# Letting the projection matmuls borrow the recurrence's two PSUM banks while no recurrence chain runs

A Trainium2 kernel in Tile, reviewed for correctness before it was run.

## The reference

~~~python
import jax, jax.numpy as jnp
from jax import lax
import numpy as np
D_MODEL = 1024
BATCH = 1
SEQ = 512
DEPTH = 1
CHUNK = 64
N_META = 16
HEAD_DIM = 64
D_RW = D_MODEL // 2
H_RW = D_RW // HEAD_DIM
D_FX = D_MODEL // 2
H_FX = D_FX // HEAD_DIM
LORA_W = 64
LORA_A = 64
LORA_G = 128
D_FF = 4 * D_MODEL
QBLK = 128
C_RW = 3 * D_RW + LORA_W + LORA_A + LORA_G
C_FX = 3 * D_FX + H_FX
C_GATE = 2 * D_MODEL
C_IN = C_RW + C_FX + C_GATE
NORM_EPS = 1e-6
GN_EPS = 64e-5
DECAY_OFFSET = 0.5
kernel_name = "rwkv7_fox_gated_hybrid_trunk"
def rmsnorm(x, g):
    xf = x.astype(jnp.float32)
    y = xf * lax.rsqrt(jnp.mean(xf * xf, axis=-1, keepdims=True) + NORM_EPS)
    return (y * g.astype(jnp.float32)).astype(x.dtype)
def token_shift(f):
    return jnp.pad(f, ((0, 0), (1, 0), (0, 0)))[:, :-1]
def wkv7_scan(r, w, k, v, a, b):
    Bn, Ln, Hn, Nn = r.shape
    s0 = jnp.zeros((Bn, Hn, Nn, Nn), jnp.float32)
    xs = tuple(jnp.moveaxis(t, 1, 0) for t in (r, w, k, v, a, b))
    def step(S, inp):
        rt, wt, kt, vt, at, bt = inp
        sa = jnp.einsum('bhij,bhj->bhi', S, at)
        S = S * wt[:, :, None, :] + sa[..., None] * bt[:, :, None, :] + vt[..., None] * kt[:, :, None, :]
        yt = jnp.einsum('bhij,bhj->bhi', S, rt)
        return S, yt
    _, y = lax.scan(step, s0, xs)
    return jnp.moveaxis(y, 0, 1)
def rwkv7_branch(feat, mu, w0, w_lora_up, a0, a_lora_up, g_lora_up, k_k, k_a, r_k, lnx_g, lnx_b):
    Bn, Ln, _ = feat.shape
    f = feat.astype(jnp.float32)
    f = f + mu * (token_shift(f) - f)
    r, k, v, wd, ad, gd = jnp.split(
        f, [D_RW, 2 * D_RW, 3 * D_RW, 3 * D_RW + LORA_W, 3 * D_RW + LORA_W + LORA_A], axis=-1)
    w_log = -jax.nn.softplus(-(w0 + jnp.tanh(wd) @ w_lora_up)) - DECAY_OFFSET
    decay = jnp.exp(-jnp.exp(w_log))
    a = jax.nn.sigmoid(a0 + ad @ a_lora_up)
    g = jax.nn.sigmoid(gd) @ g_lora_up
    hv = lambda t: t.reshape(Bn, Ln, H_RW, HEAD_DIM)
    kk = hv(k * k_k)
    kk = kk / jnp.maximum(jnp.sqrt(jnp.sum(kk * kk, axis=-1, keepdims=True)), 1e-12)
    k = k * (1.0 + (a - 1.0) * k_a)
    a_h = hv(a)
    y = wkv7_scan(hv(r), hv(decay), hv(k), hv(v), -kk, kk * a_h)
    mean = jnp.mean(y, axis=-1, keepdims=True)
    var = jnp.mean(jnp.square(y - mean), axis=-1, keepdims=True)
    y = (y - mean) * lax.rsqrt(var + GN_EPS)
    y = y.reshape(Bn, Ln, D_RW) * lnx_g + lnx_b
    bonus = jnp.sum(hv(r) * hv(k) * r_k, axis=-1, keepdims=True) * hv(v)
    return (y + bonus.reshape(Bn, Ln, D_RW)) * g
def head_rmsnorm(t, g):
    tf = t.astype(jnp.float32)
    return tf * lax.rsqrt(jnp.mean(tf * tf, axis=-1, keepdims=True) + NORM_EPS) * g
def fox_branch(feat, b_f, q_gain, k_gain):
    Bn, Ln, _ = feat.shape
    q, k, v, fl = jnp.split(feat, [D_FX, 2 * D_FX, 3 * D_FX], axis=-1)
    q = head_rmsnorm(q.reshape(Bn, Ln, H_FX, HEAD_DIM), q_gain)
    k = head_rmsnorm(k.reshape(Bn, Ln, H_FX, HEAD_DIM), k_gain)
    v = v.reshape(Bn, Ln, H_FX, HEAD_DIM)
    log_f = jax.nn.log_sigmoid(fl.astype(jnp.float32) + b_f)
    Lp = -(-Ln // QBLK) * QBLK
    pad = Lp - Ln
    q = jnp.pad(q, ((0, 0), (0, pad), (0, 0), (0, 0)))
    k = jnp.pad(k, ((0, 0), (0, pad), (0, 0), (0, 0)))
    v = jnp.pad(v, ((0, 0), (0, pad), (0, 0), (0, 0)))
    F = jnp.cumsum(jnp.pad(log_f, ((0, 0), (0, pad), (0, 0))), axis=1)
    F = jnp.transpose(F, (0, 2, 1))
    kpos = jnp.arange(Lp)
    scale = HEAD_DIM ** -0.5
    def block(i):
        start = i * QBLK
        qb = lax.dynamic_slice_in_dim(q, start, QBLK, axis=1)
        Fq = lax.dynamic_slice_in_dim(F, start, QBLK, axis=2)
        logits = jnp.einsum('bqhd,bkhd->bhqk', qb, k).astype(jnp.float32) * scale
        logits = logits + (Fq[..., None] - F[:, :, None, :])
        qpos = start + jnp.arange(QBLK)
        mask = kpos[None, :] <= qpos[:, None]
        p = jax.nn.softmax(jnp.where(mask, logits, -jnp.inf), axis=-1)
        return jnp.einsum('bhqk,bkhd->bqhd', p.astype(v.dtype), v)
    out = lax.map(block, jnp.arange(Lp // QBLK))
    out = jnp.moveaxis(out, 0, 1).reshape(Bn, Lp, D_FX)
    return out[:, :Ln]
def setup_inputs(seed: int = 0) -> dict:
    key = jax.random.key(seed)
    ks = jax.random.split(key, 26)
    nrm = lambda k, shape, s: jax.random.normal(k, shape, jnp.float32) * s
    L = DEPTH
    return {
        "x": nrm(ks[0], (BATCH, SEQ, D_MODEL), 1.0),
        "meta": nrm(ks[1], (N_META, D_MODEL), 1.0),
        "norm_mix": 1.0 + nrm(ks[2], (L, D_MODEL), 0.02),
        "w_in": nrm(ks[3], (L, D_MODEL, C_IN), D_MODEL ** -0.5),
        "b_gate": nrm(ks[4], (L, C_GATE), 0.1),
        "b_f": 1.0 + nrm(ks[5], (L, H_FX), 0.5),
        "tm_mu": jax.random.uniform(ks[6], (L, C_RW), jnp.float32),
        "w0": jax.random.uniform(ks[7], (L, D_RW), jnp.float32, -4.0, 1.0),
        "w_lora_up": nrm(ks[8], (L, LORA_W, D_RW), LORA_W ** -0.5),
        "a0": nrm(ks[9], (L, D_RW), 0.1),
        "a_lora_up": nrm(ks[10], (L, LORA_A, D_RW), LORA_A ** -0.5),
        "g_lora_up": nrm(ks[11], (L, LORA_G, D_RW), LORA_G ** -0.5),
        "k_k": 0.85 + nrm(ks[12], (L, D_RW), 0.05),
        "k_a": 1.0 + nrm(ks[13], (L, D_RW), 0.05),
        "r_k": nrm(ks[14], (L, H_RW, HEAD_DIM), 0.1),
        "lnx_g": 1.0 + nrm(ks[15], (L, D_RW), 0.02),
        "lnx_b": nrm(ks[16], (L, D_RW), 0.02),
        "q_gain": 1.0 + nrm(ks[17], (L, HEAD_DIM), 0.02),
        "k_gain": 1.0 + nrm(ks[18], (L, HEAD_DIM), 0.02),
        "w_out_rw": nrm(ks[19], (L, D_RW, D_MODEL), D_RW ** -0.5),
        "w_out_fx": nrm(ks[20], (L, D_FX, D_MODEL), D_FX ** -0.5),
        "w_o": nrm(ks[21], (L, D_MODEL, D_MODEL), D_MODEL ** -0.5),
        "norm_mlp": 1.0 + nrm(ks[22], (L, D_MODEL), 0.02),
        "w_up": nrm(ks[23], (L, D_MODEL, D_FF), D_MODEL ** -0.5),
        "w_down": nrm(ks[24], (L, D_FF, D_MODEL), D_FF ** -0.5),
    }
def reference(x, meta, norm_mix, w_in, b_gate, b_f, tm_mu, w0, w_lora_up, a0, a_lora_up,
              g_lora_up, k_k, k_a, r_k, lnx_g, lnx_b, q_gain, k_gain, w_out_rw, w_out_fx,
              w_o, norm_mlp, w_up, w_down):
    Bn = x.shape[0]
    meta_b = jnp.broadcast_to(meta.astype(x.dtype)[None], (Bn, N_META, D_MODEL))
    h = jnp.concatenate([meta_b, x], axis=1)
    for l in range(DEPTH):
        u = rmsnorm(h, norm_mix[l])
        proj = u @ w_in[l]
        feat_rw = proj[..., :C_RW]
        feat_fx = proj[..., C_RW:C_RW + C_FX]
        gates = jax.nn.sigmoid((proj[..., C_RW + C_FX:] + b_gate[l]).astype(jnp.float32))
        y_rw = rwkv7_branch(feat_rw, tm_mu[l], w0[l], w_lora_up[l], a0[l], a_lora_up[l],
                            g_lora_up[l], k_k[l], k_a[l], r_k[l], lnx_g[l], lnx_b[l])
        y_fx = fox_branch(feat_fx, b_f[l], q_gain[l], k_gain[l])
        merged = gates[..., :D_MODEL] * (y_rw @ w_out_rw[l]) + gates[..., D_MODEL:] * (y_fx @ w_out_fx[l])
        h = h + (merged @ w_o[l]).astype(h.dtype)
        z = rmsnorm(h, norm_mlp[l])
        h = h + (jnp.square(jax.nn.relu(z @ w_up[l])) @ w_down[l]).astype(h.dtype)
    return h[:, N_META:]
_drawn_inputs = setup_inputs
def setup_inputs(seed=0):
    import zlib
    import numpy as np
    out = dict(_drawn_inputs(seed))
    spreads = {}
    factors = {'norm_mix': 3.954,
     'b_gate': 3.612,
     'a0': 4.921,
     'k_k': 64.0,
     'k_a': 3.592,
     'lnx_g': 186.686,
     'lnx_b': 196.254,
     'q_gain': 38.164,
     'k_gain': 38.022,
     'norm_mlp': 12.945}
    for name, (base, spread) in spreads.items():
        noise = np.random.default_rng([zlib.crc32(name.encode()), seed]).standard_normal(out[name].shape)
        drawn = base * np.exp(spread * noise) if base else spread * noise
        out[name] = __import__('jax').numpy.asarray(drawn.astype(out[name].dtype))
    for name, factor in factors.items():
        out[name] = (out[name] * factor).astype(out[name].dtype)
    return out
~~~

## The kernel before

This version passed the check below.

Parts that the change does not touch are left out, as marked.

~~~python
import bisect
import math
from contextlib import ExitStack, nullcontext
import concourse.bass as bass
import concourse.tile as tile
from concourse import mybir
from concourse._compat import with_exitstack
F32 = mybir.dt.float32
F32R = mybir.dt.float32r
BF16 = mybir.dt.bfloat16
I32 = mybir.dt.int32
AF = mybir.ActivationFunctionType
ALU = mybir.AluOpType
AX = mybir.AxisListType
PSUM = bass.MemoryType.PSUM
DRAM = bass.MemoryType.DRAM
T = 528
NM = 16
S = 512
TP = 576
PADT = TP - T
NCH = 9
HT = T // 2
KB = 8
CDEC = math.exp(-0.5)
SLICES = (4, 4, 4, 4)
FIRST = (0, 4, 8, 12)
C_MU = 0
C_W0 = 14
C_A0 = 18
C_KK = 22
C_KA = 26
C_RK = 30
C_LG = 34
C_LB = 38
C_QG = 42
C_KG = 43
C_BG = 44
C_BF = 60
C_GN = 61
C_FL = 69
N_PAR = C_FL + 64
B_LORA = 0
B_GD = 1
B_PAIR = 2
B_GATE = 2 + 24
# ... lines 47 to 50 left out
class Clock:
    SLACK = 0.15
    HOP = 0.15
    RATE = {"DVE": (0.18, 1.06e-3), "Activation": (0.25, 0.85e-3), "Pool": (0.30, 2.1e-3)}
    def __init__(self, nc):
# ... lines 56 to 59 left out
        self.urgent = False
        self.spans, self.w, self.r, self.free, self.rings = {}, {}, {}, {}, {}
    def last(self, name):
        return max(self.w.get(name, 0.0), self.r.get(name, 0.0))
    def ring(self, tag, n, bufs):
        ring = self.rings.get(tag, [])
        return max([self.last(ring[j]) for j in range(len(ring) - bufs, len(ring) - bufs + n) if 0 <= j < len(ring)] + [0.0])
    def ready(self, *aps):
        return max([self.w.get(a.tensor.name, 0.0) for a in aps] + [0.0])
    def book(self, eng, at, cost):
# ... lines 70 to 76 left out
    def read(self):
        new = self.nc.cur_bb.bb.instructions[self.seen:]
        self.seen += len(new)
        for x in new:
            outs = [o.bass_ap for o in x.outs if hasattr(o, "bass_ap")]
            ins = [o.bass_ap for o in x.ins if hasattr(o, "bass_ap")]
            if not outs:
                continue
            for o in outs:
                t = o.tensor
                if hasattr(t, "cap_key") and t.name not in self.free:
                    ring, n = self.rings.setdefault(str(t.cap_key).rsplit("_", 2)[0], []), t.tag_meta.bufs
                    self.free[t.name] = self.last(ring[-n]) if len(ring) >= n else 0.0
                    ring.append(t.name)
            names = [a.tensor.name for a in ins]
            out = outs[0].tensor.name
            eng = str(x.engine).split(".")[-1]
            def cols(a):
                return math.prod(n for _, n in a.ap[1:])
            deps = max([self.w.get(n, 0.0) for n in names] + [self.free.get(out, 0.0)])
            if eng == "PE":
                n = max(cols(outs[0]), 64)
                big = tuple(x.tile_size) == (128, 128)
                if ins[0].dtype == F32R:
                    cost = n / 2400 + 0.013
                else:
                    cost = n / 600 if big else n / 1200
                if self.form != tuple(x.tile_size):
                    self.form = tuple(x.tile_size)
                    cost += 0.1
                self.pe = end = max(self.pe, deps) + cost
            else:
                size = max([cols(a) for a in outs + (ins if "Reduce" in str(x.opcode) else [])])
                if eng in self.RATE:
                    fixed, per = self.RATE[eng]
                    end = self.book(eng, max(deps, self.last(out)), fixed + per * size) + fixed + per * size
                else:
                    cost = 0.3 + size * 128 * 4 / 2.0e5
                    end = self.book("DMA", max(deps, self.last(out)), cost) + cost + 2.0
# ... lines 116 to 121 left out
class Turns:
    ROOM = {0: 0.0, 1: 0.8, 2: 1.5, 3: 1.5, 4: 2.5, 8: 0.5}
# ... lines 124 to 129 left out
    def run(self):
        ck = self.clock
        while self.streams:
            times = []
            for s in self.streams:
                w = s[3]
                times.append(0.0 if w is None else (0.0 if w.done else math.inf) if isinstance(w, Event) else w())
            at = next((i for i, t in enumerate(times) if t + self.ROOM[self.streams[i][0]] <= ck.pe + ck.SLACK), None)
            if at is None:
                at = min(range(len(times)), key=lambda i: times[i])
                assert times[at] < math.inf, "no stream can go on"
                ck.pe = max(ck.pe, times[at])
            s = self.streams[at]
            ck.urgent = 0 <= s[0] < 2
            with self.tc.high_priority() if ck.urgent else nullcontext():
                try:
                    s[3] = next(s[2])
                except StopIteration:
                    self.streams = [x for x in self.streams if x is not s]
            ck.read()
@with_exitstack
def kernel_body(ctx, tc, ht, x, win, par, cst, gain, lora, wout, wo, wup, wdn, out, dbg=None):
# ... lines 152 to 155 left out
    V, G, A = nc.vector, nc.gpsimd, nc.scalar
# ... lines 157 to 159 left out
    cp = ctx.enter_context(tc.tile_pool(name="cp", bufs=1))
    wp = ctx.enter_context(tc.tile_pool(name="wp", bufs=2))
    dr = ctx.enter_context(tc.tile_pool(name="dr", bufs=1, space=DRAM))
    cs = cp.tile([128, 576], F32, name="cs")
    pr = cp.tile([128, N_PAR], F32, name="pr")
    ident, ones_blk, tmask, cmask = (cs[:, 128 * i:128 * i + 128] for i in range(4))
    mask16 = cs[:, 512:]
    pr1 = cp.tile([128, 14], F32, name="pr1")
    prh = cp.tile([128, 4, 4], F32, name="prh")
    qg8 = cp.tile([128, 1], F32, name="qg8")
    eps = cp.tile([128, 1], F32, name="eps")
    smask = cp.tile([128, NCH, 64], BF16, name="smask")
    def rsqrt(x, pool, tag, shape, iters=3):
        y = pool.tile(shape, F32, name=tag + "y", tag=tag + "y")
        w = pool.tile(shape, F32, name=tag + "w", tag=tag + "w")
# ... lines 175 to 183 left out
    def load_h(src, low, tag, bufs):
        raw = wp.tile([128, 512], F32, name=tag + "raw", bufs=bufs[0])
        nc.sync.dma_start(raw, src)
        hi = wp.tile([128, 512], F32R, name=tag + "hi", bufs=bufs[1])
        lo = wp.tile([128, 512], F32R, name=tag + "lo", bufs=bufs[2])
# ... lines 189 to 195 left out
    def after(ins, prev):
        tc.add_manual_dep(ins.ins, prev.ins.name, mybir.DependencyInfo(mybir.DependencyClass.NoSync, mybir.DependencyReason.DATA),
# ... lines 198 to 203 left out
    def pinned(prev):
        if table["tanh"] or table["pin"] is None:
            p = nc.scalar.preload_act_table_set("natural_log_exp_and_others")
            after(p, prev)
# ... lines 208 to 210 left out
        return table["pin"]
    def split(hi, lo, x):
        A.copy(hi, x)
        V.tensor_tensor(lo, x, hi.bitcast(F32), ALU.subtract)
    def passes(w, x):
        return ((w[0], x[0]), (w[0], x[1]), (w[1], x[0]))
    yp = ctx.enter_context(tc.tile_pool(name="yp", bufs=1))
    gates_d = [dr.tile([128, S], F32, name=f"gd{i}") for i in range(16)]
    quarters = [[wdn[i][256 * c:256 * c + 256] for c in range(8)] for i in range(4)]
    with ExitStack() as st:
        up = st.enter_context(tc.tile_pool(name="up", bufs=1))
        ps = st.enter_context(tc.tile_pool(name="ps", bufs=2, space=PSUM))
        def ppj(name="ppj"):
            return ps.tile([128, 512], F32, name=name, tag="pj", bufs=2)
        def psm(name="psm"):
            return ps.tile([128, 512], F32, name=name, tag="sm", bufs=4)
        uhi = up.tile([128, KB, T], F32R, name="uhi")
        ulo = up.tile([128, KB, T], F32R, name="ulo")
        U = (uhi, ulo)
        def proj(blk, evac, parts=((0, HT), (HT, T)), w=None):
            w = w or load_w(win[blk], (G, V))
            for a0, a1 in parts:
                po = ppj("pj")[:, :a1 - a0]
                n = 0
                for k in range(KB):
                    for a, b in passes(wk(w, k), U):
                        mm(po, a, b[:, k, a0:a1], start=n == 0, stop=n == 23)
                        n += 1
                evac(po, slice(a0, a1))
        SEQ = ((NM, T),)
        rp = st.enter_context(tc.tile_pool(name="rp", bufs=1))
        def tshift(blk, dst):
            tm = rp.tile([128, 1 + T], F32, name="tm")
            V.memset(tm[:, 0:1], 0.0)
            def evac(po, sl):
# ... lines 246 to 250 left out
        lhi = up.tile([128, 2, T], F32R, name="lhi")
        llo = up.tile([128, 2, T], F32R, name="llo")
        fF = rp.tile([8, T], F32, name="fF", tag="lc")
        fF_d = dr.tile([8, T], F32, name="fF_d")
        f0 = rp.tile([8, T], F32, name="f0", tag="tha")
        f1 = rp.tile([8, T], F32, name="f1", tag="sq")
        lfs = [rp.tile([128, TP], F32, name=f"lf{i}", tag=("okk", "orr")[i]) for i in range(2)]
        lf, gf = (x[:, :T] for x in lfs)
        with tc.tile_pool(name="xp", bufs=2) as xp:
            ones = xp.tile([128, 128], F32, name="ones", bufs=1)
            V.memset(ones, 1.0)
            xt = [yp.tile([128, KB, HT], F32, name=f"xt{t}", tag=("y_rw", "y_fx")[t]) for t in range(2)]
# ... lines 263 to 270 left out
            wf = [xp.tile([128, 64], F32R, name=f"wf{i}", bufs=1) for i in range(2)]
            split(wf[0], wf[1], pr[:, C_FL:])
            rss = []
            for t in range(2):
                tk = slice(HT * t, HT * t + HT)
                for c in range(4):
                    sq = xp.tile([128, 2, HT], F32, name="sq", bufs=3)
# ... lines 278 to 292 left out
                rs = xp.tile([128, HT], F32, name="rs")
# ... lines 294 to 307 left out
            act(f1, f1, AF.Ln, bias=1.0)
            V.scalar_tensor_tensor(f1, f0, 0.0, f1, ALU.min, ALU.subtract)
            V.memset(f0, 1.0)
            V.tensor_tensor_scan(fF, f0, f1, 0.0, ALU.mult, ALU.subtract)
# ... lines 312 to 325 left out
        y_rw = yp.tile([128, 4, S], F32, name="y_rw")
        y_fx = yp.tile([128, 4, S], F32, name="y_fx")
# ... lines 328 to 333 left out
        G.memset(smask[:, :, 0:1], 0.0)
        act(gf, gf, AF.Tanh, scale=0.5)
        V.tensor_scalar(gf, gf, 0.5, 0.5, ALU.mult, ALU.add)
        split(lhi[:, B_GD, :], llo[:, B_GD, :], gf)
        fp = st.enter_context(tc.tile_pool(name="fp", bufs=1))
        Tt = rp.tile([128, 2, NCH, 64], F32, name="Tt")
        G.memset(Tt, 0.0)
        ck = Clock(nc)
        turns = Turns(tc, ck)
        hss = [slice(0, 64), slice(64, 128)]
        def banks(n):
            return ck.ring("sm", n, 4)
        jobs = []
        asked = [0]
        def ask(rank, blk, begin, parts=((0, HT), (HT, T)), need=None):
            ev = Event()
            jobs.append((rank, asked[0], blk, begin, parts, ev, need))
            jobs.sort(key=lambda j: j[:2])
            asked[0] += 1
            return ev
        def fetch(job):
            raws = []
            for j in range(2):
                raw = wp.tile([128, 512], F32, name="wraw", bufs=4)
                nc.sync.dma_start(raw, win[job[2]][:, 512 * j:512 * j + 512])
# ... lines 359 to 361 left out
        def convert(job, raws):
            low = V if len(converted) < 2 else G
            converted.append(job)
            w = []
            for raw in raws:
                hi = wp.tile([128, 512], F32R, name="whi", bufs=4)
                lo = wp.tile([128, 512], F32R, name="wlo", bufs=4)
# ... lines 369 to 372 left out
        def projections(total):
            fetched, done = None, 0
            while done < total:
                if fetched is None:
                    yield lambda: 0.0 if jobs else math.inf
                    fetched = fetch(jobs.pop(0))
                cur = convert(*fetched)
                fetched = fetch(jobs.pop(0)) if jobs else None
                while cur is not None:
                    (_, _, _, begin, parts, ev, need), w = cur
                    nxt = convert(*fetched) if fetched else None
                    fetched = fetch(jobs.pop(0)) if jobs else None
                    if need is not None:
                        yield need
                    evac = begin()
                    for a0, a1 in parts:
                        po = None
                        n = 0
                        for k in range(KB):
                            if k % 2 == 0 or a1 - a0 > 300:
                                yield lambda f=po is None: max(ck.ready(*w[k // 4]), ck.ring("pj", 1, 2) if f else 0.0)
                            if po is None:
                                po = ppj("pj")[:, :a1 - a0]
                            for a, b in passes(wk(w, k), U):
                                mm(po, a, b[:, k, a0:a1], start=n == 0, stop=n == 23)
                                n += 1
                        evac(po, slice(a0, a1))
                    ev.done = True
                    done += 1
                    cur = nxt
        def gate_job(i):
            def begin():
                def evac(po, sl):
                    gt = wp.tile([128, S], F32, name="gt", tag="wraw", bufs=4)
                    act(gt, po, AF.Identity, bias=pr[:, C_BG + i:C_BG + i + 1])
# ... lines 408 to 413 left out
        def fox_features():
            for p in range(4):
# ... lines 416 to 418 left out
                def ask_normed(blk, parts, name):
                    d = {}
                    def begin():
                        c0 = parts[0][0]
                        d["f"] = f = fp.tile([128, T - c0], F32, name=name, bufs=2)
                        d["sq"] = sq = fp.tile([128, T], F32, name="fsq", tag="fsq", bufs=2)
# ... lines 425 to 430 left out
                def normed(d, parts, gcol):
                    yield d["in"]
                    f, sq = d["f"], d["sq"]
                    yield lambda: max(ck.ready(sq), banks(len(parts)))
                    pin = None
                    for a0, a1 in parts:
                        pq = psm("pssq")[:, :a1 - a0]
                        for hs in hss:
                            mm(pq[hs], ones_blk[hs, hs], sq[hs, a0:a1], start=True, stop=True)
                        pin = pin or pinned(d["s"])
                        after(act(sq[:, a0:a1], pq, AF.Ln, bias=eps, scale=1.0 / 64), pin)
                    c0 = parts[0][0]
                    act(sq[:, c0:], sq[:, c0:], AF.Exp, scale=-0.5)
# ... lines 444 to 447 left out
                def begin():
                    d["v"] = fp.tile([128, T], F32, name="vf", tag="fsq", bufs=2)
# ... lines 450 to 454 left out
                vf = d["v"]
                yield lambda: max(ck.ready(vf), banks(2))
                vt = fp.tile([128, 4, 128], F32, name="vt", bufs=2)
                vm = fp.tile([48, 128], F32, name="vm", bufs=2)
# ... lines 459 to 468 left out
        def attention():
            for p in range(4):
# ... lines 471 to 473 left out
                for e in range(2):
                    nF = fp.tile([128, T], F32, name=f"nF{e}")
                    nc.sync.dma_start(nF, fF_d[2 * p + e:2 * p + e + 1, :].to_broadcast([128, T]))
                    along.append(nF)
                def scored(i):
                    n = NM + 128 * (i + 1)
                    parts = [(0, n)] if n <= 512 else [(0, n - 256), (n - 256, n)]
                    yield lambda: max(ck.ready(q, k), banks(2 * len(parts)))
                    scs = [[], []]
                    for a, b in parts:
# ... lines 484 to 488 left out
                    for e in range(2):
                        pe = fp.tile([128, T], F32, name="pe", bufs=2)
                        nm = fp.tile([128, 2], F32, name="nm", bufs=3)
                        least = 3e38
                        for x, (sc, a, b) in enumerate(scs[e]):
                            if b == n:
                                V.tensor_tensor(sc[:, b - a - 128:], sc[:, b - a - 128:], cmask, ALU.add)
                            V.tensor_tensor_reduce(pe[:, a:b], sc, along[e][:, a:b], -1.0, least, ALU.add, ALU.min, nm[:, x:x + 1])
                            least = nm[:, x:x + 1]
                        rsum = fp.tile([128, 1], F32, name="rsum", bufs=3)
# ... lines 499 to 503 left out
                def turned(i, pes):
                    pTs = []
                    pTm = fp.tile([48, 128], F32, name="pTm")
                    for e in range(2):
                        pe, m = pes[e], slice(32 * e, 32 * e + 16)
                        yield lambda: max(ck.ready(pe), banks(1 + i // 3))
                        pt = psm("ppt")
                        ptm = pt[:16, 384:] if i < 3 else psm("ppm")[:16, :128]
                        nc.tensor.transpose(ptm, pe[:, :NM], ident)
                        for j in range(i + 1):
                            nc.tensor.transpose(pt[:, 128 * j:128 * j + 128], pe[:, NM + 128 * j:NM + 128 * j + 128], ident)
                        pT = fp.tile([128, 4, 128], F32, name="pT", bufs=2)
# ... lines 516 to 519 left out
                def mixed(i, pTs):
                    yield lambda: max(ck.ready(vt, vm, *pTs[0], *pTs[1]), banks(1))
                    py = psm("py")[:, :128]
                    for e, hs in enumerate(hss):
                        mm(py[hs], vm[32 * e:32 * e + 16, hs], pTs[e][1], start=True, stop=False)
                    for j in range(i + 1):
                        for e, hs in enumerate(hss):
                            mm(py[hs], vt[:, j, hs], pTs[e][0][:, j, :], start=False, stop=j == i)
                    A.copy(y_fx[:, p, 128 * i:128 * i + 128], py)
                pes = yield from scored(0)
                for i in range(4):
# ... lines 531 to 540 left out
        def load_lora(p, part, bufs):
            raw = rp.tile([128, 128], F32, name="lraw", tag="yT")
            nc.sync.dma_start(raw, lora[p][:, 128 * part:128 * part + 128])
            lw = [wp.tile([128, 128], F32R, name=f"lw{part}{i}", bufs=bufs) for i in range(2)]
# ... lines 545 to 547 left out
        class Pair:
# ... lines 549 to 552 left out
            def ask_block(self, name, i, bufs=1, need=None):
                def begin():
                    t = rp.tile([128, TP], F32, name=name, bufs=bufs)
# ... lines 556 to 563 left out
            def decay(self):
                p = self.p
                lw = load_lora(p, 0, 1)
                self.sg = sg = rp.tile([128, TP], F32, name="sg")
                self.tha = rp.tile([128, TP], F32, name="tha")
                dst = [pad(sg), pad(self.tha)]
                for a0, a1 in ((0, HT), (HT, T)):
                    yield lambda: max(ck.ready(*lw), banks(2))
                    pos = [psm("pup")[:, :HT] for i in range(2)]
                    for n, (wi, xi) in enumerate(((0, 0), (0, 1), (1, 0))):
                        for po, hs in zip(pos, hss):
                            mm(po, lw[wi][hs], (lhi, llo)[xi][hs, 0, a0:a1], start=n == 0, stop=n == 2)
                    for i in range(2):
                        tanh(dst[i][:, a0:a1], pos[i], bias=prh[:, i, p:p + 1], scale=0.5)
                V.tensor_scalar(dst[0], dst[0], 0.5, 0.5, ALU.mult, ALU.add)
                self.lc = lc = rp.tile([128, TP], F32, name="lc")
                V.tensor_tensor_scan(lc, smask.rearrange("p a b -> p (a b)"), sg, 0.0, ALU.mult, ALU.add)
                self.P = P = rp.tile([128, NCH, 64], F32, name="P")
                act(P.rearrange("p a b -> p (a b)"), lc, AF.Exp, scale=-CDEC)
                act(lc, lc, AF.Exp, scale=CDEC)
                self.pend = rp.tile([128, NCH], F32, name="pend", bufs=4)
                V.tensor_copy(self.pend, P[:, :, 63])
            def keys(self):
                p = self.p
                okr, thr, kp, pinv = self.okk[:, PADT:], self.tha[:, PADT:], self.sg, v9(self.lc)
                self.sq = sq = rp.tile([128, TP], F32, name="sq")
# ... lines 590 to 603 left out
                self.BK = BK = rp.tile([128, NCH, 3, 64], F32, name="BK", tag="BK")
# ... lines 605 to 608 left out
            def rows(self):
                kkn, r3, P = v9(self.okk), v9(self.orr), self.P
                self.L = []
                for e, hs in enumerate(hss):
                    l1 = rp.tile([128, NCH, 128], F32, name=f"L{e}", bufs=2)
# ... lines 614 to 618 left out
                self.dg = dg = rp.tile([128, NCH, 64], F32, name="dg")
                for hs in hss:
                    G.tensor_tensor(dg[hs], bc(ident[hs, hs], 1, NCH), P[hs, :, 63:64].to_broadcast([64, NCH, 64]), ALU.mult)
            def bonus(self):
                rkb = rp.tile([128, 128], F32, name="rkb", tag="yT")
                V.tensor_scalar(rkb, ones_blk, self.col(C_RK), None, ALU.mult)
                yield lambda: max(ck.ready(rkb, self.sq), banks(1))
                bp = psm("pbn")
                for hs in hss:
                    mm(bp[hs], rkb[hs, hs], self.sq[hs, :S], start=True, stop=True)
                self.bv = bv = rp.tile([128, S], F32, name="bv", bufs=2)
                V.tensor_tensor(bv, bp, self.ov[:, 64:], ALU.mult)
                act(bv, bv, AF.Identity, bias=self.col(C_LB))
            def scores(self):
                BK, L = self.BK, self.L
                self.Bm = Bm = rp.tile([128, NCH, 128], F32, name="Bm", bufs=2)
                for c0 in range(0, NCH, 3):
                    yield lambda: max(ck.ready(BK, *L) if c0 == 0 else 0.0, banks(2))
                    sps = [psm("psr").rearrange("p (a b) -> p a b", b=128) for e in range(2)]
                    for j in range(3):
# ... lines 639 to 644 left out
            def keys_turned(self):
                BK, dg = self.BK, self.dg
                self.bkT = bkT = rp.tile([128, 2, NCH, 64], F32, name="bkT", bufs=2)
                for c0 in range(0, NCH, 3):
                    yield lambda: max(ck.ready(BK, dg), banks(2))
                    pbs = [v9(psm("pbt")) for e in range(2)]
                    for c in range(c0, c0 + 3):
# ... lines 652 to 655 left out
        def inverse(g, Bms, late):
            n2 = 2 * NCH
            low = [(slice(64 * e, 64 * e + 32), slice(64 * e + 32, 64 * e + 64)) for e in range(2)]
            Ain = rp.tile([128, 32, 32], F32, name="Ain", tag="Ain")
            G.memset(Ain[:, :, n2:], 0.0)
            AX_ = rp.tile([128, 2, 1152], F32, name="AX", tag="BK")
# ... lines 662 to 677 left out
            tmp = rp.tile([128, 256], F32, name="tmp", tag="yT")
# ... lines 679 to 683 left out
            TT = rp.tile([128, 32, 32], F32, name="TT", tag="Ain")
# ... lines 685 to 700 left out
            for b0 in range(0, n2, 6):
                yield lambda: max(ck.ready(Dn), banks(1))
                p1 = six("pw", b0, lambda n: Bms[n // NCH][:, n % NCH, :64], lambda n: Dn[:, n, :])
                V.tensor_tensor(W2[:, b0:b0 + 6, :], p1, bc(mask16, 1, 6), ALU.mult)
            for b0 in range(0, n2, 6):
                yield lambda: max(ck.ready(W2), banks(2))
                p1 = six("pw", b0, lambda n: Tt2[:, n, :], lambda n: W2[:, n, :])
                p2 = six("pw", b0, lambda n: W2[:, n, :], lambda n: Tt2[:, n, :])
                V.tensor_tensor(Dn[:, b0:b0 + 6, :], Dn[:, b0:b0 + 6, :], p1, ALU.add)
                V.tensor_tensor(Tt2[:, b0:b0 + 6, :], Tt2[:, b0:b0 + 6, :], p2, ALU.add)
            W = rp.tile([128, n2, 32], F32, name="W", tag="orr")
            late()
            yield lambda: max(ck.ready(Dn, Tt2), banks(2))
            pws = [psm("pw")[:, :NCH * 32].rearrange("p (a b) -> p a b", b=32) for pr_ in range(2)]
            for pr_ in range(2):
# ... lines 716 to 718 left out
                for r0, r1 in low:
                    A.copy(W[r1, NCH * pr_:NCH * pr_ + NCH], pws[pr_][r1])
            yield lambda: max(ck.ready(W), banks(2))
            pws = [psm("pw2")[:, :NCH * 32].rearrange("p (a b) -> p a b", b=32) for pr_ in range(2)]
            for pr_ in range(2):
# ... lines 724 to 728 left out
        def chain(g, prs):
            y = y_rw[:, 2 * g:2 * g + 2, :].rearrange("p a (b c) -> p a b c", c=64)
            lws = [load_lora(2 * g + pr_, 1, 2) for pr_ in range(2)]
            def ppy(name):
                return ps.tile([128, 512], F32, name=name, tag="py", bufs=1)
            def new_uv(c):
                uv = rp.tile([128, 2, 2, 2, 64], F32, name="uv", bufs=2)
# ... lines 736 to 740 left out
                return uv
            yield lambda: ck.ready(Tt, prs[1].bkT)
            uv = new_uv(0)
            for e, hs in enumerate(hss):
                V.memset(uv[hs, 1, e, :, :], 0.0)
            for c in range(NCH):
                yield lambda: ck.ready(uv)
                ch = ps.tile([128, 512], F32, name="pch", tag="ch", bufs=1)[:, :384].rearrange("p (a b c) -> p a b c", b=2, c=64)
                for pr_ in range(2):
                    for e, hs in enumerate(hss):
                        mm(ch[hs, 0, pr_, :], prs[pr_].L[e][:, c, :64], uv[:, 1, e, pr_, :], start=True, stop=True)
                Rs = rp.tile([128, 2, 64], F32, name="Rs")
                V.tensor_copy(Rs, ch[:, 0])
                yield lambda: ck.ready(Rs)
                for pr_ in range(2):
                    for hs in hss:
                        mm(ch[hs, 1, pr_, :], Tt[hs, pr_, c, :], Rs[hs, pr_], start=True, stop=True)
                for e, hs in enumerate(hss):
                    V.tensor_copy(uv[hs, 0, e], ch[hs, 1])
                if c < NCH - 1:
                    nxt = new_uv(c + 1)
                    if c == NCH - 2:
                        values_read[g].done = True
                    SP = rp.tile([128, 2, 64], F32, name="SP")
                    for e, hs in enumerate(hss):
                        for pr_ in range(2):
                            act(SP[hs, pr_], uv[hs, 1, e, pr_], AF.Copy, scale=prs[pr_].pend[hs, c:c + 1])
                yield lambda: max(ck.ready(uv), ck.ring("py", 1, 1))
                if c < NCH - 1:
                    for pr_ in range(2):
                        for e, hs in enumerate(hss):
                            mm(ch[hs, 2, pr_, :], prs[pr_].bkT[:, e, c, :], uv[:, 0, e, pr_, :], start=True, stop=True)
                    for e, hs in enumerate(hss):
                        V.tensor_tensor(nxt[hs, 1, e], ch[hs, 2], SP[hs], ALU.add)
                if c > 0:
                    py = v9(ppy("pyy"))
                    for pr_ in range(2):
                        for e, hs in enumerate(hss):
                            mm(py[hs, pr_, :], prs[pr_].L[e][:, c, 64:128], uv[:, 1, e, pr_, :], start=pr_ == 0, stop=False)
                    for pr_ in range(2):
                        for e, hs in enumerate(hss):
                            mm(py[hs, pr_, :], prs[pr_].Bm[hs, c, 64:128], uv[hs, 0, e, pr_, :], start=False, stop=pr_ == 1)
                    A.copy(y[:, :, c - 1, :], py[:, :2, :])
                if c in (4, 8):
                    turns.add(4, group_norm(g, y[:, :, c - 4:c, :], c - 4, prs, lws))
                if c < NCH - 1:
                    uv = nxt
            chained[g].done = True
        def group_norm(g, y, c0, prs, lws):
            st1 = rp.tile([128, 2, 4], F32, name="st1")
            V.tensor_reduce(st1, y, AX.X, ALU.add)
            V.tensor_scalar(st1, st1, 1.0 / 64, None, ALU.mult)
            V.tensor_tensor(y, y, bc(st1, 3, 64), ALU.subtract)
            ysq = rp.tile([128, 2, 4, 64], F32, name="ysq", tag="Ain")
            act(ysq, y, AF.Square)
            st2 = rp.tile([128, 2, 4], F32, name="st2")
            V.tensor_reduce(st2, ysq, AX.X, ALU.add)
            V.tensor_scalar(st2, st2, 1.0 / 64, 64e-5, ALU.mult, ALU.add)
            rs = rsqrt(st2, rp, "rsg", [128, 2, 4])
            V.tensor_tensor(y, y, bc(rs, 3, 64), ALU.mult)
            for pr_ in range(2):
                p = 2 * g + pr_
                yield lambda: max(ck.ready(y_rw), banks(2))
                yT = rp.tile([128, 4, 64], F32, name="yT", bufs=1)
                pt = psm("pyt").rearrange("p (a b) -> p a b", b=128)
# ... lines 806 to 819 left out
        def recurrent():
# ... lines 821 to 824 left out
            for g in range(2):
                prs = pairs[2 * g:2 * g + 2]
                for j, q in enumerate(prs):
# ... lines 828 to 836 left out
                    q.rows()
                    done.done = True
                    yield from q.scores()
                    if j == 0:
                        yield from prs[1].decay()
                    yield from q.keys_turned()
                    yield q.v_in
                    if j == 0 and g > 0:
                        yield normalised[0][1]
                    yield from q.bonus()
                yield from inverse(g, [q.Bm for q in prs], (lambda: pairs[2].ask_keys(inverted[0])) if g == 0 else lambda: None)
                inverted[g].done = True
                turns.add(0, chain(g, prs))
                if g == 0:
                    pairs[2].ask_values(values_read[0])
                    yield from pairs[2].decay()
            yield normalised[1][1]
        turns.add(1, recurrent())
        turns.add(2, attention())
        turns.add(3, fox_features())
        turns.add(8, projections(24 + 16))
        for i in range(16):
            ask(9, B_GATE + i, gate_job(i), SEQ)
        with tc.manual_schedule(engines={mybir.EngineType.PE}):
            turns.run()
        dump("y_rw", y_rw.rearrange("p a b -> p (a b)"))
        dump("y_fx", y_fx.rearrange("p a b -> p (a b)"))
    hp = ctx.enter_context(tc.tile_pool(name="hp", bufs=1))
    hres = hp.tile([128, 4, 1024], F32, name="hres")
    yhi = hp.tile([128, KB, S], F32R, name="yhi", tag="zhi")
    ylo = hp.tile([128, KB, S], F32R, name="ylo", tag="zlo")
    ps = ctx.enter_context(tc.tile_pool(name="ps2", bufs=4, space=PSUM))
    def ppo():
        return ps.tile([128, 512], F32, name="po")
    def ppd():
        return ps.tile([128, 512], F32, name="pd")
    with ExitStack() as st:
        mp = st.enter_context(tc.tile_pool(name="mp", bufs=1))
# ... lines 875 to 877 left out
        mhi = mp.tile([128, KB, S], F32R, name="mhi")
        mlo = mp.tile([128, KB, S], F32R, name="mlo")
        table["pin"] = None
        for m in range(KB):
            w = load_w(wout[m])
            pp = []
            for br in range(2):
                g = mp.tile([128, S], F32, name=f"gl{br}", bufs=2)
# ... lines 886 to 898 left out
        M = (mhi, mlo)
        wohi = mp.tile([128, KB, 512], F32R, name="wohi")
        wolo = mp.tile([128, KB, 512], F32R, name="wolo")
        gB = mp.tile([128, 1024], F32, name="gB2")
# ... lines 903 to 905 left out
        zhi = hp.tile([128, KB, S], F32R, name="zhi", tag="zhi")
        zlo = hp.tile([128, KB, S], F32R, name="zlo", tag="zlo")
        pin = pinned(merged)
        early = []
        for j in range(2):
            we = yp.tile([128, 2, 2, 512], F32R, name=f"we{j}", tag=("y_rw", "y_fx")[j])
            for x in range(2):
                raw = wp.tile([128, 512], F32, name="wraw", bufs=4)
# ... lines 914 to 917 left out
        for b2 in range(4):
            w = load_w(wo[0, b2])
            for i, b1 in [(i, b1) for b1 in range(2) for i in range(4)] if b2 < 3 else [(i, b1) for i in range(4) for b1 in range(2)]:
                k = 2 * b2 + b1
                for n, (a, b) in enumerate(passes(M, w[b1])):
                    mm(pd[i], a[:, k, 128 * i:128 * i + 128], b, start=k == 0 and n == 0, stop=k == 7 and n == 2)
        for k in range(KB):
            raw = wp.tile([128, 512], F32, name="wraw", bufs=4)
            nc.sync.dma_start(raw, wo[1, k // 2][:, 512 * (k % 2):512 * (k % 2) + 512])
            split(wohi[:, k, :], wolo[:, k, :], raw)
        ssb = mp.tile([128, 4], F32, name="ssb")
        for i in range(4):
            hr = hres[:, i, :512]
            V.tensor_tensor(hr, hr, pd[i], ALU.add)
            xt = mp.tile([128, 1024], F32, name="xt2", bufs=2)
            act(xt[:, :512], hr, AF.Square, accum_out=ssb[:, i:i + 1])
            V.tensor_scalar(ssb[:, i:i + 1], ssb[:, i:i + 1], 1.0 / 1024, 1e-6, ALU.mult, ALU.add)
        for i in range(4):
# ... lines 936 to 943 left out
            xt = mp.tile([128, 1024], F32, name="xt2", bufs=2)
            ss = mp.tile([128, 1], F32, name="ss2", bufs=2)
# ... lines 946 to 959 left out
    Z = (zhi, zlo)
    with ExitStack() as st:
        dp = st.enter_context(tc.tile_pool(name="dp", bufs=1))
# ... lines 963 to 968 left out
        def up_evac(po, out):
            r = dp.tile([128, 512], F32, name="r", bufs=2)
# ... lines 971 to 984 left out
        FACTORS = (A11, B11), (A12, B21), (A22, T4), (S2, T2), (S3, T3), (S1, T1), (S4, B22)
        AHEAD = 2
        line = [(right, p0, j) for p0, n_pairs in zip(FIRST, SLICES) for _, right in FACTORS for j in range(n_pairs)]
        ready = []
        sums = {}
        def quarter(right, pair, pool=dp, name="traw", bufs=3):
            raw = pool.tile([128, 512], F32, name=name, bufs=bufs)
            nc.sync.dma_start(raw, quarters[right][pair // 2][128 * (pair % 2):128 * (pair % 2) + 128])
            return raw
        def factor_sums(p0, j):
            pair = p0 + j
            b11, b12, b22, b21 = (quarter(x, pair) for x in (B11, B12, B22, B21))
            for x, c, d in (T1, b11, b12), (T3, b12, b22), (T2, T1, b22), (T4, T2, b21):
                t = dp.tile([128, 512], F32, name=f"t{x}{j}")
                G.tensor_tensor(t, sums[c, pair] if c in (T1, T2) else c, d, ALU.add)
                sums[x, pair] = t
        def right_factor(right, pair):
            return sums[right, pair] if (right, pair) in sums else quarter(right, pair, wp, "wraw", 4)
        def fill(n):
            while line and len(ready) < n:
                right, p, j = line.pop(0)
                raw = right_factor(right, p + j)
                hi = wp.tile([128, 512], F32R, name="whi", bufs=4)
                lo = wp.tile([128, 512], F32R, name="wlo", bufs=4)
                split(hi, lo, raw)
                ready.append((hi, lo))
        hr = [[hres[:, 2 * a:2 * a + 2, 512 * b:512 * b + 512] for b in range(2)] for a in range(2)]
        v1, v5 = (dp.tile([128, 2, 512], F32, name=name) for name in ("v1", "v5"))
# ... lines 1013 to 1016 left out
        for p0, n_pairs in zip(FIRST, SLICES):
            fhi = dp.tile([128, max(SLICES), 7, 256], F32R, name="fhi")
            flo = dp.tile([128, max(SLICES), 7, 256], F32R, name="flo")
# ... lines 1020 to 1026 left out
            for n, b_ in enumerate(blocks):
                if held:
                    w, po = held.pop(0)
                    up_part(w, po, 256, 512)
                else:
                    w = load_w(wup[b_])
                    po = ppo()
# ... lines 1034 to 1036 left out
                if n % 2 == 0:
                    R = yp.tile([128, 8, 256], F32, name="R", tag=("y_rw", "y_fx")[n // 2 % 2])
                    up_evac(po, R[:, 0:8:7, :])
                else:
                    up_evac(po, R[:, 1:3, :])
                    left_factors(fhi, flo, n // 2, R)
# ... lines 1043 to 1106 left out
            added(0, 1, S4, ALU.subtract, last)
def host_layout(x, meta, norm_mix, w_in, b_gate, b_f, tm_mu, w0, w_lora_up, a0, a_lora_up, g_lora_up, k_k, k_a, r_k,
                lnx_g, lnx_b, q_gain, k_gain, w_out_rw, w_out_fx, w_o, norm_mlp, w_up, w_down):
    import numpy as np
# ... lines 1111 to 1157 left out
def kernel(**inputs):
# ... lines 1159 to 1164 left out
    for name, a in packed.items():
        a = np.ascontiguousarray(a)
        arrays[f"in_{name}"] = a
        args.append(nc.dram_tensor(f"in_{name}", a.shape, mybir.dt.from_np(a.dtype), kind="ExternalInput").ap())
    out = nc.dram_tensor("out_0", (S, 1024), F32, kind="ExternalOutput").ap()
# ... lines 1170 to 1174 left out
~~~

## The change

The input projections had only the two "pj" PSUM banks, so a new accumulation group often had to wait for an older one to be evacuated. The banks tagged "ch" and "py" belong to the recurrence chain and are idle until a chain starts. The change spreads the four opening groups over all four banks. Later, `block_bank` picks the bank that the clock model says is free earliest, offering "ch" and "py" only while the counter `chains` is zero.

~~~diff
--- before.py
+++ after.py
@@ -219,19 +219,20 @@
     quarters = [[wdn[i][256 * c:256 * c + 256] for c in range(8)] for i in range(4)]
     with ExitStack() as st:
         up = st.enter_context(tc.tile_pool(name="up", bufs=1))
         ps = st.enter_context(tc.tile_pool(name="ps", bufs=2, space=PSUM))
-        def ppj(name="ppj"):
-            return ps.tile([128, 512], F32, name=name, tag="pj", bufs=2)
+        opening = ["pj", "pj", "ch", "py"]
+        def ppj(tag):
+            return ps.tile([128, 512], F32, name="pj", tag=tag, bufs=2 if tag == "pj" else 1)
         def psm(name="psm"):
             return ps.tile([128, 512], F32, name=name, tag="sm", bufs=4)
         uhi = up.tile([128, KB, T], F32R, name="uhi")
         ulo = up.tile([128, KB, T], F32R, name="ulo")
         U = (uhi, ulo)
         def proj(blk, evac, parts=((0, HT), (HT, T)), w=None):
             w = w or load_w(win[blk], (G, V))
             for a0, a1 in parts:
-                po = ppj("pj")[:, :a1 - a0]
+                po = ppj(opening.pop(0))[:, :a1 - a0]
                 n = 0
                 for k in range(KB):
                     for a, b in passes(wk(w, k), U):
                         mm(po, a, b[:, k, a0:a1], start=n == 0, stop=n == 23)
@@ -342,8 +343,14 @@
         turns = Turns(tc, ck)
         hss = [slice(0, 64), slice(64, 128)]
         def banks(n):
             return ck.ring("sm", n, 4)
+        chains = [0]
+        def block_bank():
+            free = [(ck.ring("pj", 1, 2), 0, "pj")]
+            if not chains[0]:
+                free += [(ck.ring(tag, 1, 1), 1, tag) for tag in ("ch", "py")]
+            return min(free)
         jobs = []
         asked = [0]
         def ask(rank, blk, begin, parts=((0, HT), (HT, T)), need=None):
             ev = Event()
@@ -389,11 +396,11 @@
                         po = None
                         n = 0
                         for k in range(KB):
                             if k % 2 == 0 or a1 - a0 > 300:
-                                yield lambda f=po is None: max(ck.ready(*w[k // 4]), ck.ring("pj", 1, 2) if f else 0.0)
+                                yield lambda f=po is None: max(ck.ready(*w[k // 4]), block_bank()[0] if f else 0.0)
                             if po is None:
-                                po = ppj("pj")[:, :a1 - a0]
+                                po = ppj(block_bank()[2])[:, :a1 - a0]
                             for a, b in passes(wk(w, k), U):
                                 mm(po, a, b[:, k, a0:a1], start=n == 0, stop=n == 23)
                                 n += 1
                         evac(po, slice(a0, a1))
@@ -785,8 +792,9 @@
                     turns.add(4, group_norm(g, y[:, :, c - 4:c, :], c - 4, prs, lws))
                 if c < NCH - 1:
                     uv = nxt
             chained[g].done = True
+            chains[0] -= 1
         def group_norm(g, y, c0, prs, lws):
             st1 = rp.tile([128, 2, 4], F32, name="st1")
             V.tensor_reduce(st1, y, AX.X, ALU.add)
             V.tensor_scalar(st1, st1, 1.0 / 64, None, ALU.mult)
@@ -845,8 +853,9 @@
                         yield normalised[0][1]
                     yield from q.bonus()
                 yield from inverse(g, [q.Bm for q in prs], (lambda: pairs[2].ask_keys(inverted[0])) if g == 0 else lambda: None)
                 inverted[g].done = True
+                chains[0] += 1
                 turns.add(0, chain(g, prs))
                 if g == 0:
                     pairs[2].ask_values(values_read[0])
                     yield from pairs[2].decay()
~~~

## The check

The check is the build for the chip, then a run in the instruction-level simulator with its race detector on. The run must end, and the outputs must be finite and agree with the reference within bounds. The ways it can end:

A. it passes
B. a data race: two accesses to the same memory (SBUF, PSUM or DRAM) that nothing orders, a PSUM bank conflict among them
C. a semaphore race: a wait that different increments can meet, or an increment or clear that is not ordered with a wait and can change what the wait sees
D. deadlock or hang: instructions wait on each other for ever, whether the build finds the cycle, the simulator stops, or the run times out
E. NaN or inf turns up in an output or on the way
F. wrong values: finite, but they differ from the reference by more than the check allows
G. a read of memory that was never written or still holds another tile's data, or an access out of bounds
H. the build refuses the kernel: no space, an operand or instruction that the hardware rules do not allow, or a check of the builder such as low-precision accumulation
I. the chip stops the program with an error

## The review, before the run

**PSUM space.** "sm" has 4 banks, "pj" 2, "ch" 1 and "py" 1, which makes eight of 2 KiB. The new `ppj` keeps the shape and the per-tag `bufs`, so nothing grows. The Trainium skill's PSUM page gives eight banks per partition, so the budget is exactly full, as before.

**Opening list.** `opening` holds four tags. The blocks before the turns are `B_LORA` and `B_GD`, with two parts each, so four pops match. The remaining 24 + 16 blocks go through `projections`. A left-out call of `ppj` without an argument would break the build, but none is visible.

**Accumulation flags.** Each group owns a whole bank, with `start=n == 0` and `stop=n == 23`. No two open groups share a bank, so has_written bits are not cleared under another group. Numerics are unchanged.

**Clock keys.** "pj" and "py" were already looked up with `ck.ring`, and "ch" follows the same form. An empty ring gives 0.0. `min(free)` compares tuples whose second and third fields break ties. After the first rotation it acts as least recently used, so about half of the groups opened without a chain land on "ch" or "py".

**Chain overlap.** The second group's preparation waits on `yield normalised[0][1]`, so chain 0 has emitted its last step before chain 1 is added. The counter stays at 0 or 1.

**Handover from projection to chain: the place of least trust.** A projection group is not atomic. It yields inside its k loop: `if k % 2 == 0 or a1 - a0 > 300`. A 264-column part runs in four turns and a 512-column part in eight. The bank is picked at the first turn and the evacuation `evac(po, ...)` is emitted after the last.

`chains[0] += 1` stops new groups from taking "ch" or "py". It does nothing about a group already open there. `turns.add(0, chain(g, prs))` follows at once with rank 0.

The chain waits for `ck.ready(Tt, prs[1].bkT)` and then for `ck.ready(uv)`, and next first-writes its tile with `tag="ch", bufs=1`. Neither wait asks whether a projection still holds the bank. The later `ck.ring("py", 1, 1)` does not help either. `ring` returns the last access recorded so far, which for a half-done group is its latest matmul. `new_uv` is partly hidden and may use "py" even earlier.

PE order is fixed by `tc.manual_schedule(engines={mybir.EngineType.PE})`. Suppose the chain's first "ch" matmul precedes the rest of an open group on "ch". It then waits for the slot. The slot waits for the evacuation, which waits for the group's later matmuls, and those stand behind the chain's matmul in the PE stream. That is a cycle over a one-slot tag, which the build reports.

Rough timing from the clock's own costs:
- A turn of a 264-column part is 6 × (264/2400 + 0.013) ≈ 0.74 µs.
- A turn of a 512-column part is 3 × 0.226 ≈ 0.68 µs.
- Evacuating `Tt` and preparing `uv` take perhaps 2 to 3 µs, so about three or four filler turns, fewer if attention takes some.
- A gate group with five or more turns left does not finish in that time.

There are two chain starts, and projection work is likely still queued at both. At each, an open group sits on a borrowed bank roughly 40% of the time. Whether it bites depends on the exact interleaving, but no line excludes it. A safe form would refuse these tags well before the chain is added, or make the chain wait until a borrowed group has been evacuated.

**Handover from chain to projection.** The chain emits its last "py" copy before `chains[0] -= 1`, so a later borrower only waits on earlier PE work. This is safe.

**Races and stale reads.** Tile orders slot reuse and same-bank accesses, and every element read by `evac` is written by its group. No new path for a race or NaN was found.

A 0.38, B 0.01, C 0.01, D 0.54, E 0.01, F 0.01, G 0.01, H 0.03, I 0.00

Forecast: D.

## The result

The version deadlocked.

~~~text
DeadlockException: Deadlock detected!
Tile ov_2762 (needed by I-2763, InstMemset from kernel.py::546) is waiting for a slot of tag 'ov' (without tag= or offset=, a tile's tag is its name) of pool 'rp' (bufs=2); all of that tag's slots are held by ov_1091, ov_687.
Tile nF0_3103 (needed by I-3104, InstDMACopy from kernel.py::483) is waiting for a slot of tag 'nF0' (without tag= or offset=, a tile's tag is its name) of pool 'fp' (bufs=1); all of that tag's slots are held by nF0_1474.
Tile nF1_3105 (needed by I-3106, InstDMACopy from kernel.py::483) is waiting for a slot of tag 'nF1' (without tag= or offset=, a tile's tag is its name) of pool 'fp' (bufs=1); all of that tag's slots are held by nF1_1476.
Tile okk_3054 (needed by I-3055, InstMemset from kernel.py::546) is waiting for a slot of tag 'okk' (without tag= or offset=, a tile's tag is its name) of pool 'rp' (bufs=1); all of that tag's slots are held by okk_2422.
Tile sg_2934 (needed by I-2936, InstMemset from kernel.py::546) is waiting for a slot of tag 'sg' (without tag= or offset=, a tile's tag is its name) of pool 'rp' (bufs=1); all of that tag's slots are held by sg_1988.
Tile tha_2935 (needed by I-2937, InstMemset from kernel.py::546) is waiting for a slot of tag 'tha' (without tag= or offset=, a tile's tag is its name) of pool 'rp' (bufs=1); all of that tag's slots are held by tha_1989.
Tile tm_2575 (needed by I-2576, InstMemset from kernel.py::245) is waiting for a slot of tag 'tm' (without tag= or offset=, a tile's tag is its name) of pool 'rp' (bufs=1); all of that tag's slots are held by tm_2424.
Tile whi_2105 (needed by I-2107, InstTensorCopy from kernel.py::376) is waiting for a slot of tag 'whi' (without tag= or offset=, a tile's tag is its name) of pool 'wp' (bufs=4); all of that tag's slots are held by whi_1577, whi_1737, whi_1741, whi_2101.
Tile orr_3189 (needed by I-3190, InstMemset from kernel.py::546) is waiting for a slot of tag 'orr' (without tag= or offset=, a tile's tag is its name) of pool 'rp' (bufs=1); all of that tag's slots are held by orr_2573.
Tile pch_2062 (needed by I-2063, InstMatmult from kernel.py::758) is waiting for a slot of tag 'ch' of pool 'ps' (bufs=1); all of that tag's slots are held by pj_1918.
If the tiles on a line above must be live at the same time, raise bufs= for their tag or give some of them another tag.
  line 1179, in kernel: with tile.TileContext(nc) as tc:
~~~

## The repair

A later version passed the same check. Against the failing version:

~~~diff
--- before.py
+++ after.py
@@ -338,19 +338,19 @@
         split(lhi[:, B_GD, :], llo[:, B_GD, :], gf)
         fp = st.enter_context(tc.tile_pool(name="fp", bufs=1))
         Tt = rp.tile([128, 2, NCH, 64], F32, name="Tt")
         G.memset(Tt, 0.0)
         ck = Clock(nc)
         turns = Turns(tc, ck)
         hss = [slice(0, 64), slice(64, 128)]
         def banks(n):
             return ck.ring("sm", n, 4)
-        chains = [0]
+        chains, lent = [0], []
         def block_bank():
             free = [(ck.ring("pj", 1, 2), 0, "pj")]
             if not chains[0]:
                 free += [(ck.ring(tag, 1, 1), 1, tag) for tag in ("ch", "py")]
             return min(free)
         jobs = []
         asked = [0]
         def ask(rank, blk, begin, parts=((0, HT), (HT, T)), need=None):
             ev = Event()
@@ -393,23 +393,27 @@
                         yield need
                     evac = begin()
                     for a0, a1 in parts:
                         po = None
                         n = 0
                         for k in range(KB):
                             if k % 2 == 0 or a1 - a0 > 300:
                                 yield lambda f=po is None: max(ck.ready(*w[k // 4]), block_bank()[0] if f else 0.0)
                             if po is None:
-                                po = ppj(block_bank()[2])[:, :a1 - a0]
+                                tag = block_bank()[2]
+                                po = ppj(tag)[:, :a1 - a0]
+                                lent.extend([tag] * (tag != "pj"))
                             for a, b in passes(wk(w, k), U):
                                 mm(po, a, b[:, k, a0:a1], start=n == 0, stop=n == 23)
                                 n += 1
                         evac(po, slice(a0, a1))
+                        if tag in lent:
+                            lent.remove(tag)
                     ev.done = True
                     done += 1
                     cur = nxt
         def gate_job(i):
             def begin():
                 def evac(po, sl):
                     gt = wp.tile([128, S], F32, name="gt", tag="wraw", bufs=4)
                     act(gt, po, AF.Identity, bias=pr[:, C_BG + i:C_BG + i + 1])
                     nc.sync.dma_start(gates_d[i], gt)
@@ -710,18 +714,19 @@
                 p1 = six("pw", b0, lambda n: Bms[n // NCH][:, n % NCH, :64], lambda n: Dn[:, n, :])
                 V.tensor_tensor(W2[:, b0:b0 + 6, :], p1, bc(mask16, 1, 6), ALU.mult)
             for b0 in range(0, n2, 6):
                 yield lambda: max(ck.ready(W2), banks(2))
                 p1 = six("pw", b0, lambda n: Tt2[:, n, :], lambda n: W2[:, n, :])
                 p2 = six("pw", b0, lambda n: W2[:, n, :], lambda n: Tt2[:, n, :])
                 V.tensor_tensor(Dn[:, b0:b0 + 6, :], Dn[:, b0:b0 + 6, :], p1, ALU.add)
                 V.tensor_tensor(Tt2[:, b0:b0 + 6, :], Tt2[:, b0:b0 + 6, :], p2, ALU.add)
             W = rp.tile([128, n2, 32], F32, name="W", tag="orr")
+            chains[0] += 1
             late()
             yield lambda: max(ck.ready(Dn, Tt2), banks(2))
             pws = [psm("pw")[:, :NCH * 32].rearrange("p (a b) -> p a b", b=32) for pr_ in range(2)]
             for pr_ in range(2):
                 for c in range(NCH):
                     for r0, r1 in low:
                         mm(pws[pr_][r1, c, :], Bms[pr_][r0, c, 32:64], Dn[r0, NCH * pr_ + c, :32], start=True, stop=True)
                 for r0, r1 in low:
                     A.copy(W[r1, NCH * pr_:NCH * pr_ + NCH], pws[pr_][r1])
@@ -740,24 +745,24 @@
                 return ps.tile([128, 512], F32, name=name, tag="py", bufs=1)
             def new_uv(c):
                 uv = rp.tile([128, 2, 2, 2, 64], F32, name="uv", bufs=2)
                 pv = ppy("pvt").rearrange("p (a b) -> p a b", b=128)
                 for pr_ in range(2):
                     nc.tensor.transpose(pv[:64, pr_, :], prs[pr_].ov[:, 64 * c:64 * c + 64], ident)
                 for e in range(2):
                     A.copy(uv[hss[1 - e], :, e, :, :], bc(pv[:64, :2, 64 * e:64 * e + 64], 1, 2))
                 return uv
-            yield lambda: ck.ready(Tt, prs[1].bkT)
+            yield lambda: math.inf if lent else max(ck.ready(Tt, prs[1].bkT), ck.ring("py", 1, 1))
             uv = new_uv(0)
             for e, hs in enumerate(hss):
                 V.memset(uv[hs, 1, e, :, :], 0.0)
             for c in range(NCH):
-                yield lambda: ck.ready(uv)
+                yield lambda: max(ck.ready(uv), ck.ring("ch", 1, 1) if c == 0 else 0.0)
                 ch = ps.tile([128, 512], F32, name="pch", tag="ch", bufs=1)[:, :384].rearrange("p (a b c) -> p a b c", b=2, c=64)
                 for pr_ in range(2):
                     for e, hs in enumerate(hss):
                         mm(ch[hs, 0, pr_, :], prs[pr_].L[e][:, c, :64], uv[:, 1, e, pr_, :], start=True, stop=True)
                 Rs = rp.tile([128, 2, 64], F32, name="Rs")
                 V.tensor_copy(Rs, ch[:, 0])
                 yield lambda: ck.ready(Rs)
                 for pr_ in range(2):
                     for hs in hss:
@@ -848,19 +853,18 @@
                     if j == 0:
                         yield from prs[1].decay()
                     yield from q.keys_turned()
                     yield q.v_in
                     if j == 0 and g > 0:
                         yield normalised[0][1]
                     yield from q.bonus()
                 yield from inverse(g, [q.Bm for q in prs], (lambda: pairs[2].ask_keys(inverted[0])) if g == 0 else lambda: None)
                 inverted[g].done = True
-                chains[0] += 1
                 turns.add(0, chain(g, prs))
                 if g == 0:
                     pairs[2].ask_values(values_read[0])
                     yield from pairs[2].decay()
             yield normalised[1][1]
         turns.add(1, recurrent())
         turns.add(2, attention())
         turns.add(3, fox_features())
         turns.add(8, projections(24 + 16))
~~~

## Which parts matter

Each of these was run through the same check:

- only the part of the repair at lines 347 to 347 (from `chains = [0]`) of the failing version: deadlocked, as before
- only the part of the repair at lines 719 to 719 (from `late()`) of the failing version: passed the check
- only the part of the repair at lines 754 to 857 (from `yield lambda: ck.ready(uv)`) of the failing version: deadlocked, as before

## Why

**Fault.** A projection group may be left half issued on a bank that the chain is about to claim. `block_bank` offers "ch" and "py" while `chains[0]` is zero. The group that takes one yields inside its k loop (`if k % 2 == 0 or a1 - a0 > 300`). Only the chain's start raises the counter, with `chains[0] += 1` directly before `turns.add(0, chain(g, prs))`. That refuses new loans but does not recall an open one, and no wait in the chain asks about it.

**Order in the failing build.** The holder, `pj_1918`, comes first in code order; the name is the one `ppj` gives, so it is a projection group on "ch". The waiter, `pch_2062`, comes later, and its first matmul is I-2063.

`pch_2062` is the c = 0 tile: the tag has one slot, and a later trip would have found an earlier `pch` in it. It belongs to the first chain, because the two "ov" slots are still held and a third `ov` waits. Those two are the first two pairs' values, which that chain reads.

**Where the group stood.** The "whi" line shows it. `convert` writes two `whi` tiles per block, so `whi_1577` is the second of its block. `whi_1737` and `whi_1741` are the next block's, converted before the current block's groups are issued. `whi_2101` and `whi_2105` come only after that block has been fully issued. So `pj_1918`, between 1741 and 2101, belongs to the block of `whi_1577`.

`whi_2101` did get a slot, so every matmul for k = 0 to 3 of that block was done. `whi_1577` is still held, so at least one for k = 4 to 7 was not. `pj_1918` is therefore the block's last part, interrupted in its second half.

**Cycle.** PE order is fixed by `tc.manual_schedule`. I-2063 waits for the "ch" slot. The slot waits for the evacuation of `pj_1918`, which waits for its last matmuls, and those stand behind I-2063. The other lines fit work stuck behind the halted PE stream; they were not traced one by one.

**Repair.** The line that decides in the runs is `chains[0] += 1` placed before `late()`, inside `inverse`. Alone it passed. It stops lending at least two yields earlier (two are shown after `late()` in `inverse`), and in that run any open group was finished before the chain's first write. By itself that is a margin, not a guarantee.

That run also kept the old increment, so each chain added two and took off one. The counter never returned to zero, and lending ended for good at the first `late()`. The run therefore says nothing about the second handover with lending resumed. The full repair removes the old increment and stays balanced.

The structural cure is `lent` with `math.inf if lent`: the chain cannot start until the borrowed group's evacuation has been emitted. With the old increment left in place, this gate would cover an open loan without the earlier increment (not run). The bare declaration of `lent` deadlocked, as it must.

The clock waits `ck.ring("py", 1, 1)` and `ck.ring("ch", 1, 1)` only delay a turn: `ring` returns the last access recorded so far, which for an open group is its latest matmul. The run with the "ch" wait deadlocked. It also dropped the old increment, leaving borrowing open during the first chain, so it does not test that wait cleanly.

**Not settled.** Which projection block owned `pj_1918`, and whether the second handover would also have failed.

## On a chip

This version never reaches a chip, because the build finds the cycle. The same order written with hand-made semaphores would hang: the Trainium skill's TensorE page says matmuls start and complete in program order, so PE would wait at the chain's matmul for a result of matmuls queued behind it. This rests on that page and the code; no chip run is shown.

## The review in hindsight

The review was right, and the step that decided it was asking what `chains[0] += 1` does to a loan already made: "It does nothing about a group already open there." It then followed the k-loop yield, the fixed PE order and the one-slot tag to the cycle on "ch" that the tool reports. It also saw that `ck.ring` returns only the latest matmul of a half-done group, which explains why a clock wait is no guard.

The timing part is weaker. "2 to 3 µs" and "roughly 40% of the time" rest on no line shown, and left A at 0.38. Finding the hazard did not need them: no line makes a group finish before the chain starts, and that was visible without any estimate. Whether this build's interleaving would hit it did depend on the clock model, as the review said.

Its suggested fixes, refusing the tags earlier or making the chain wait for evacuation, are both in the repair. It did not say that the first alone is only a margin.

## What to carry to other kernels

When a one-slot PSUM tag gains a second user, check whether that user can be suspended between its first matmul and its evacuation. If engine order is fixed as traced, the other user's first write must not be emitted in that interval. A flag that refuses new loans does not recall an open one, and a timing model's "last access" does not show that a group is finished. Stopping the loans earlier can pass a run without closing the case, so look for a gate on the open loan, or for a group that cannot be suspended while it holds the bank.
